# Start-up adaLN modulation units: new split between the vector and tensor engines, quarter-by-quarter ring loads, double-buffered accumulator

A Trainium2 kernel in raw Bass, reviewed for correctness before it was run.

## The reference

~~~python
import jax, jax.numpy as jnp
from jax import lax
import numpy as np
D_MODEL = 2048
BATCH = 1
SEQ = 256
DEPTH = 2
N_MIXERS = 2
N_HEADS = 16
HEAD_DIM = D_MODEL // N_HEADS
Q_BLOCK = 128
CONV_WIDTH = 3
D_FF = 4 * D_MODEL
N_MOD = 6
RMS_EPS = 1e-6
FORGET_BIAS_CENTER = 3.0
kernel_name = 'fox_shortconv_hybrid_adaln'
def rmsnorm(x, gain):
    xf = x.astype(jnp.float32)
    inv = lax.rsqrt(jnp.mean(xf * xf, axis=-1, keepdims=True) + RMS_EPS)
    return (xf * inv).astype(x.dtype) * gain
def modulate(h, shift, scale):
    return h * (1.0 + scale[:, None, :]) + shift[:, None, :]
def fox_attention(q, k, v, log_f):
    B, H, S, Dh = q.shape
    nb = S // Q_BLOCK
    F = jnp.cumsum(log_f.astype(jnp.float32), axis=-1)
    q_blocks = q.reshape(B, H, nb, Q_BLOCK, Dh).transpose(2, 0, 1, 3, 4)
    F_blocks = F.reshape(B, H, nb, Q_BLOCK).transpose(2, 0, 1, 3)
    k_pos = jnp.arange(S)
    scale = HEAD_DIM ** -0.5
    def one_block(args):
        blk, q_i, F_i = args
        s = jnp.einsum('bhqd,bhkd->bhqk', q_i, k).astype(jnp.float32) * scale
        s = s + F_i[..., :, None] - F[..., None, :]
        q_pos = blk * Q_BLOCK + jnp.arange(Q_BLOCK)
        causal = k_pos[None, :] <= q_pos[:, None]
        s = jnp.where(causal, s, -jnp.inf)
        p = jax.nn.softmax(s, axis=-1)
        return jnp.einsum('bhqk,bhkd->bhqd', p.astype(v.dtype), v)
    out = lax.map(one_block, (jnp.arange(nb), q_blocks, F_blocks))
    return out.transpose(1, 2, 0, 3, 4).reshape(B, H, S, Dh)
def fox_mixer(h, w_in, b_f, w_out):
    B, S, D = h.shape
    proj = h @ w_in
    q, k, v, f_logit = jnp.split(proj, [D, 2 * D, 3 * D], axis=-1)
    to_heads = lambda t: t.reshape(B, S, N_HEADS, HEAD_DIM).transpose(0, 2, 1, 3)
    log_f = jax.nn.log_sigmoid((f_logit + b_f).astype(jnp.float32)).transpose(0, 2, 1)
    o = fox_attention(to_heads(q), to_heads(k), to_heads(v), log_f)
    o = o.transpose(0, 2, 1, 3).reshape(B, S, D)
    return o @ w_out
def short_conv_mixer(h, w_in, conv_w, w_out):
    S = h.shape[1]
    proj = h @ w_in
    b_gate, c_gate, u = jnp.split(proj, 3, axis=-1)
    u = c_gate * u
    u_pad = jnp.pad(u, ((0, 0), (CONV_WIDTH - 1, 0), (0, 0)))
    y = sum(conv_w[tap] * u_pad[:, tap:tap + S, :] for tap in range(CONV_WIDTH))
    return (b_gate * y) @ w_out
def sq_relu_mlp(h, w_up, w_down):
    return jnp.square(jax.nn.relu(h @ w_up)) @ w_down
def setup_inputs(seed: int = 0) -> dict:
    key = jax.random.key(seed)
    ks = jax.random.split(key, 16)
    D = D_MODEL
    n_fox = (DEPTH + 1) // 2
    n_conv = DEPTH // 2
    nrm = lambda k, shape, fan_in, mult=1.0: jax.random.normal(k, shape, jnp.float32) * (mult * fan_in ** -0.5)
    return {
        'x': jax.random.normal(ks[0], (BATCH, SEQ, D), jnp.float32),
        'c': jax.random.normal(ks[1], (BATCH, D), jnp.float32),
        'ada_w': nrm(ks[2], (DEPTH, D, N_MOD * D), D, 0.5),
        'ada_b': 0.01 * jax.random.normal(ks[3], (DEPTH, N_MOD * D), jnp.float32),
        'norm_mix': 1.0 + 0.02 * jax.random.normal(ks[4], (DEPTH, D), jnp.float32),
        'norm_mlp': 1.0 + 0.02 * jax.random.normal(ks[5], (DEPTH, D), jnp.float32),
        'fox_w_in': nrm(ks[6], (n_fox, D, 3 * D + N_HEADS), D),
        'fox_b_f': FORGET_BIAS_CENTER + 0.1 * jax.random.normal(ks[7], (n_fox, N_HEADS), jnp.float32),
        'fox_w_out': nrm(ks[8], (n_fox, D, D), D),
        'conv_w_in': nrm(ks[9], (n_conv, D, 3 * D), D),
        'conv_w': nrm(ks[10], (n_conv, CONV_WIDTH, D), CONV_WIDTH),
        'conv_w_out': nrm(ks[11], (n_conv, D, D), D),
        'mlp_w_up': nrm(ks[12], (DEPTH, D, D_FF), D),
        'mlp_w_down': nrm(ks[13], (DEPTH, D_FF, D), D_FF),
        'final_norm': 1.0 + 0.02 * jax.random.normal(ks[14], (D,), jnp.float32),
    }
def reference(x, c, ada_w, ada_b, norm_mix, norm_mlp, fox_w_in, fox_b_f, fox_w_out,
              conv_w_in, conv_w, conv_w_out, mlp_w_up, mlp_w_down, final_norm):
    c_act = jax.nn.silu(c)
    for i in range(DEPTH):
        mod = c_act @ ada_w[i] + ada_b[i]
        sh_mix, sc_mix, g_mix, sh_mlp, sc_mlp, g_mlp = jnp.split(mod, N_MOD, axis=-1)
        h = modulate(rmsnorm(x, norm_mix[i]), sh_mix, sc_mix)
        j = i // N_MIXERS
        if i % N_MIXERS == 0:
            mix = fox_mixer(h, fox_w_in[j], fox_b_f[j], fox_w_out[j])
        else:
            mix = short_conv_mixer(h, conv_w_in[j], conv_w[j], conv_w_out[j])
        x = x + g_mix[:, None, :] * mix
        h = modulate(rmsnorm(x, norm_mlp[i]), sh_mlp, sc_mlp)
        x = x + g_mlp[:, None, :] * sq_relu_mlp(h, mlp_w_up[i], mlp_w_down[i])
    return rmsnorm(x, final_norm)
_drawn_inputs = setup_inputs
def setup_inputs(seed=0):
    import zlib
    import numpy as np
    out = dict(_drawn_inputs(seed))
    spreads = {}
    factors = {'norm_mix': 4.547, 'norm_mlp': 4.27, 'fox_b_f': 64.0, 'final_norm': 7.657}
    for name, (base, spread) in spreads.items():
        noise = np.random.default_rng([zlib.crc32(name.encode()), seed]).standard_normal(out[name].shape)
        drawn = base * np.exp(spread * noise) if base else spread * noise
        out[name] = __import__('jax').numpy.asarray(drawn.astype(out[name].dtype))
    for name, factor in factors.items():
        out[name] = (out[name] * factor).astype(out[name].dtype)
    return out
~~~

## The kernel before

This version passed the check below.

Parts that the change does not touch are left out, as marked.

~~~python
from contextlib import ExitStack
import concourse.bass as bass
from concourse import mybir
F32 = mybir.dt.float32
F32R = mybir.dt.float32r
ACT = mybir.ActivationFunctionType
ALU = mybir.AluOpType
AX = mybir.AxisListType
P = 128
D = 2048
T = 256
H = 16
DH = D // H
FF = 4 * D
NMOD = 6
EPS = 1e-6
SCALE = float(DH) ** -0.5
MASKED = -1.0e30
KC = D // P
TT = T // P
NU = 512
NB = NU // P
NG = D // NU
QK = 4
NQ = KC // QK
EK = 2
NE = KC // EK
WR = 4
SLICES = FF // D
NROW = NMOD * KC
VROWS = 96
U_QKV = 0
U_OUT0 = U_QKV + 3 * NG
U_MLP0 = U_OUT0 + NG
U_CONV = U_MLP0 + 2 * NG * SLICES
U_OUT1 = U_CONV + 3 * NG
U_MLP1 = U_OUT1 + NG
U_END = U_MLP1 + 2 * NG * SLICES
A_START = 2 * NG
A_MLP0 = A_START + U_MLP0
A_CONV = A_MLP0 + NG * SLICES
A_END = 2 * NMOD * NG
RING = 8
A_TE = A_START // 2
def build(nc, x, c, ada_w, ada_b, norm_mix, norm_mlp, fox_w_in, fox_b_f, fox_w_out,
          conv_w_in, conv_w, conv_w_out, mlp_w_up, mlp_w_down, final_norm, out):
    ctx = ExitStack()
    with ctx:
        def sb(name, shape, dt=F32):
            return ctx.enter_context(nc.sbuf_tensor(name, shape, dt))
        def sem(name):
            return ctx.enter_context(nc.semaphore(name))
        with nc.sbuf_tensor("start_ring", [P, RING, QK, NU], F32) as start_ring:
            pass
        h = sb("h", [P, KC, 2, T], F32R)
        mid = sb("mid", [P, KC, 2, T], F32R)
        with ExitStack() as shared:
            def early(name, shape, dt=F32):
                return shared.enter_context(nc.sbuf_tensor(name, shape, dt))
            xrow = early("xrow", [P, TT, D])
            vrow = early("vrow", [VROWS, 4, P])
            upto = early("upto", [P, TT, T])
            wf = early("wf", [P, KC, H])
            wf_hi = early("wf_hi", [P, KC, H], F32R)
            wf_lo = early("wf_lo", [P, KC, H], F32R)
        with ExitStack() as shared:
            var = early("var", [P, T])
            inv = early("inv", [P, T])
            newton = early("newton", [P, T])
            squares = early("squares", [P, NQ, T])
        with ExitStack() as shared:
            conv_b = shared.enter_context(nc.sbuf_tensor("conv_b", [P, NB, T], F32))
            conv_c = shared.enter_context(nc.sbuf_tensor("conv_c", [P, NB, T], F32))
            conv_u = shared.enter_context(nc.sbuf_tensor("conv_u", [P, NB, T + 2], F32))
            conv_y = shared.enter_context(nc.sbuf_tensor("conv_y", [P, NB, T], F32))
# ... lines 76 to 80 left out
        xT = sb("xT", [P, KC, T])
        raw = sb("raw", [P, NQ, QK, NU])
        ada_raw = sb("ada_raw", [P, 2, QK, NU])
        w_hi = sb("w_hi", [P, WR, EK, NU], F32R)
        w_lo = sb("w_lo", [P, WR, EK, NU], F32R)
        acc = sb("acc", [P, 2, NU])
        scratch = sb("scratch", [P, 2, NB * T])
        tmp = scratch[:, 0, :].rearrange("p (j t) -> p j t", j=NB)
# ... lines 89 to 94 left out
        causal = sb("causal", [P, P], F32R)
        ones = sb("ones", [P, P])
        ones_r = sb("ones_r", [P, P], F32R)
        vcol = sb("vcol", [P, 4, VROWS])
        ca = sb("ca", [P, KC])
        ce = sb("ce", [P, 2, KC])
        mod = sb("mod", [P, 2 * NROW])
        gain = sb("gain", [P, KC])
        bf = sb("bf", [P, H])
# ... lines 104 to 110 left out
        row_max = sb("row_max", [P, TT, NB])
        exp_bias = sb("exp_bias", [P, TT, NB])
        row_sum = sb("row_sum", [P, TT, NB])
        row_inv = sb("row_inv", [P, TT, NB])
        nf_dram = nc.dram_tensor("nf_dram", (2, H, T), F32, kind="Internal").ap()
        ps = ctx.enter_context(nc.psum_tensor("ps", [P, 8, NU], F32))
        C_COL = vcol[:, 0, 0:KC]
        MIX_GAIN = [vcol[:, 0, KC * (1 + l):KC * (2 + l)] for l in range(2)]
        MLP_GAIN = [vcol[:, 0, KC * (3 + l):KC * (4 + l)] for l in range(2)]
        FINAL = vcol[:, 0, KC * 5:KC * 6]
        ada_bias = vcol[:, 1:3, :].rearrange("p a n -> p (a n)")
        taps = vcol[:, 3, 0:3 * KC]
        x_arrived = sem("x_arrived")
        vec_arrived = sem("vec_arrived")
        wf_arrived = sem("wf_arrived")
        start_arrived = [sem(f"start_arrived{i}") for i in range(RING)]
        raw_arrived = [sem(f"raw_arrived{i}") for i in range(NQ)]
        ada_arrived = [sem(f"ada_arrived{i}") for i in range(2)]
        nf_arrived = sem("nf_arrived")
        nf_stored = sem("nf_stored")
        out_written = sem("out_written")
        const_ready = sem("const_ready")
        vec_turned = sem("vec_turned")
        vec_ready = sem("vec_ready")
        c_exp = sem("c_exp")
        c_step = sem("c_step")
        x_turned = sem("x_turned")
        hi_ready = sem("hi_ready")
        split_ready = sem("split_ready")
        split_used = sem("split_used")
        half_ready = sem("half_ready")
        evacuated = sem("evacuated")
        ada_steps = sem("ada_steps")
        ada_summed = sem("ada_summed")
        mod_ready = sem("mod_ready")
        squared = sem("squared")
        var_ready = sem("var_ready")
        conv_zero = sem("conv_zero")
        reduced = sem("reduced")
# ... lines 150 to 191 left out
        def pair(e):
            return scratch[:, (e // 2) % 2, NU * (e % 2):NU * (e % 2 + 1)].rearrange("p (k t) -> p k t", k=EK)
        def ds(start, size):
            return bass.ds(start, size)
        def quarter(w, row0, q, col, width=NU):
            return w.rearrange("(k p) n -> p k n", p=P)[:, ds(row0 + QK * q, QK), ds(col, width)]
        def ada_quarter(a_layer, n, q):
            return quarter(ada_w[a_layer], 0, q, NU * n)
        @block.sync
        def _(sp):
# ... lines 202 to 210 left out
            sp.dma_start(bf[:, :], fox_b_f.broadcast_to([P, H])).then_inc(wf_arrived, 16)
            def unit(u, w, row0, col):
                for q in range(NQ):
                    sp.wait_ge(split_ready, NE * u + 2 * q + 2)
                    sp.dma_start(raw[:, q], quarter(w, row0, q, col)).then_inc(raw_arrived[q], 16)
            def mlp(l, base):
                with sp.Fori(0, SLICES) as s:
                    for n in range(NG):
                        unit(base + 2 * NG * s + n, mlp_w_up[l], 0, D * s + NU * n)
                    for n in range(NG):
                        unit(base + 2 * NG * s + NG + n, mlp_w_down[l], KC * s, NU * n)
            with sp.Fori(0, NG) as g:
                for part in range(3):
                    unit(U_QKV + 3 * g + part, fox_w_in[0], 0, D * part + NU * g)
            with sp.Fori(0, NG) as n:
                unit(U_OUT0 + n, fox_w_out[0], 0, NU * n)
            mlp(0, U_MLP0)
            with sp.Fori(0, NG) as g:
                for part in range(3):
                    unit(U_CONV + 3 * g + part, conv_w_in[0], 0, D * part + NU * g)
            with sp.Fori(0, NG) as n:
                unit(U_OUT1 + n, conv_w_out[0], 0, NU * n)
            mlp(1, U_MLP1)
            for m in range(NG):
                sp.wait_ge(out_copied0, m + 1)
                sp.wait_ge(out_copied1, m + 1)
                sp.dma_start(out[0].rearrange("(a p) n -> p a n", p=P)[:, :, NU * m:NU * (m + 1)],
                             raw[:, m, 0:TT, :]).then_inc(out_written, 16)
            sp.wait_ge(out_written, 16 * NG)
        @block.gpsimd
        def _(pool):
            for n in range(RING):
                pool.dma_start(start_ring[:, n], ada_quarter(0, n // NQ, n % NQ)).then_inc(start_arrived[n], 16)
            pool.memset(ident[:, :], 0.0).then_inc(const_ready, 1)
            pool.memset(ident_r[:, :].bitcast(F32), 0.0).then_inc(const_ready, 1)
            pool.memset(causal[:, :].bitcast(F32), 0.0).then_inc(const_ready, 1)
            pool.memset(upto[:, :, :], 1.0).then_inc(const_ready, 1)
            pool.memset(ones[:, :], 1.0).then_inc(const_ready, 1)
            pool.memset(ones_r[:, :].bitcast(F32), 1.0).then_inc(const_ready, 1)
            pool.memset(nf_row[:, :, :].bitcast(F32), 0.0).then_inc(const_ready, 1)
            pool.wait_ge(const_ready, 7)
            for m in (ident, ident_r):
                pool.affine_select(out=m[:, :], in_=m[:, :].bitcast(F32), compare_op=ALU.not_equal, fill=1.0,
                                   base=0, pattern=[[-1, P]], channel_multiplier=1).then_inc(const_ready, 1)
            pool.affine_select(out=causal[:, :], in_=causal[:, :].bitcast(F32), compare_op=ALU.is_ge, fill=MASKED,
                               base=0, pattern=[[-1, P]], channel_multiplier=1).then_inc(const_ready, 1)
            for a in range(TT):
                pool.affine_select(out=upto[:, a, :], in_=upto[:, a, :], compare_op=ALU.is_ge, fill=0.0,
                                   base=-P * a, pattern=[[1, T]], channel_multiplier=-1).then_inc(const_ready, 1)
            with pool.Fori(1, A_START * NQ // RING) as r:
                for n in range(RING):
                    if n < NQ:
                        pool.wait_ge(ada_steps, KC * (r - 1) + QK * (n + 1))
                    else:
                        pool.wait_ge(ada_summed, 2 * r)
                    pool.dma_start(start_ring[:, n], ada_quarter(0, (RING // NQ) * r + n // NQ, n % NQ)
                                   ).then_inc(start_arrived[n], 16)
            def ada_units(layer, first, a0, a1):
                with pool.Fori(a0, a1) as a:
                    for q in range(NQ):
                        if first is None or q >= 2:
                            pool.wait_ge(ada_steps, KC * (a - A_TE) + QK * (q - 1))
                        pool.dma_start(ada_raw[:, q % 2], ada_quarter(layer, a - NMOD * NG * layer, q)
                                       ).then_inc(ada_arrived[q % 2], 16)
            ada_units(0, 1, A_START, A_START + 1)
            ada_units(0, None, A_START + 1, NMOD * NG)
            ada_units(1, None, NMOD * NG, A_END)
        @block.tensor
        def _(pe):
            mm = nc.tensor.matmul
            def multiply(u, par, rhs, ada=None, tokens_out=False, ready=None, after=None):
                pe.wait_ge(evacuated, u + 1)
                for e in range(NE):
                    pe.wait_ge(split_ready, NE * u + e + NE + 1)
                    if ready is not None:
                        ready(e)
                    for kk in range(EK):
                        k = EK * e + kk
                        hi, lo = w_hi[:, e % WR, kk, :], w_lo[:, e % WR, kk, :]
                        if tokens_out:
                            for a in range(TT):
                                o = ps[:, NB * par + a, :]
                                xh, xl = rhs[:, k, 0, P * a:P * (a + 1)], rhs[:, k, 1, P * a:P * (a + 1)]
                                mm(o, xh, hi, start=(k == 0), stop=False)
                                mm(o, xl, hi, start=False, stop=False)
                                last = mm(o, xh, lo, start=False, stop=(k == KC - 1))
                        else:
                            for j in range(NB):
                                cols = slice(P * j, P * (j + 1))
                                mm(ps[:, NB * par + j, :], hi[:, cols], rhs[:, k, :, :].rearrange("p s t -> p (s t)"),
                                   start=(k == 0), stop=False)
                                last = mm(ps[:, NB * par + j, 0:T], lo[:, cols], rhs[:, k, 0, :],
                                          start=False, stop=(k == KC - 1))
                    last.then_inc(split_used, 1)
                    if e == NE // 2 - 1 and ada is not None:
                        pe.wait_ge(evacuated, u + 2)
                        ada_sum(*ada, NB * par + NB - 1 if tokens_out else NB * (1 - par))
                    if after is not None and e in after:
                        after[e]()
            def ada_sum(a, slot, bank):
                pe.wait_ge(ada_steps, KC * (a - A_TE + 1))
                for j in range(NB):
                    last = mm(ps[:, bank, j:j + 1], acc[:, slot, P * j:P * (j + 1)], ones[:, 0:1],
                              start=True, stop=True)
                last.then_inc(ada_summed, 1)
            def norm_sum(i):
                for m in range(NQ):
                    pe.wait_ge(reduced, (NQ, 2 * NQ, NQ * (2 + SLICES), NQ * (3 + SLICES),
                                         NQ * (3 + 2 * SLICES))[i] - NQ + m + 1)
                    last = mm(ps[:, 0, 0:T], ones[:, :], squares[:, m, :], start=(m == 0), stop=(m == NQ - 1))
                    last.then_inc(normed, 1)
            pe.wait_ge(const_ready, 12)
            pe.wait_ge(vec_arrived, 16 * 7)
            for i in range(4):
                rows = 3 * KC if i == 3 else VROWS
                last = nc.tensor.transpose(ps[:, 7, VROWS * i:VROWS * i + rows], vrow[0:rows, i, :], ident[0:rows, 0:rows])
            last.then_inc(vec_turned, 1)
            pe.wait_ge(x_arrived, 16)
            for half in range(2):
                if half == 1:
                    pe.wait_ge(vec_ready, 1)
                for k in range(8):
                    for a in range(TT):
                        last = nc.tensor.transpose(
                            ps[:, NB * half + k // 2, T * (k % 2) + P * a:T * (k % 2) + P * (a + 1)],
                            xrow[:, a, P * (8 * half + k):P * (8 * half + k + 1)], ident[:, :])
                last.then_inc(x_turned, 1)
            pe.wait_ge(evacuated, 2)
            norm_sum(0)
            pe.wait_ge(var_ready, 1)
            with pe.Fori(0, A_START // 2) as r:
                pe.wait_ge(ada_steps, KC * r + KC)
                pe.wait_ge(mod_ready, 2 * r)
                for j in range(NB):
                    last = mm(ps[:, 0, j:j + 1], acc[:, 0, P * j:P * (j + 1)], ones[:, 0:1], start=True, stop=True)
                last.then_inc(ada_summed, 1)
                pe.wait_ge(c_step, 4)
                for k in range(KC):
                    slot = NQ + k // QK
                    if k % QK == 0:
                        pe.wait_ge(start_arrived[slot], 16 * r + 16)
                    for j in range(NB):
                        last = mm(ps[:, NB + j, 0:1], start_ring[:, slot, k % QK, P * j:P * (j + 1)], ca[:, k:k + 1],
                                  start=(k == 0), stop=(k == KC - 1))
                last.then_inc(ada_summed, 1)
            def h_chunks(i):
                return lambda e: pe.wait_ge(h_ready, NE * i + e + 1)
            def mid_chunks(sem, n):
                return lambda e: e % 2 or pe.wait_ge(sem, n + e // 2 + 1)
            pe.wait_ge(h_ready, NE)
            pe.wait_ge(f_lo, 1)
            for a in range(TT):
                for k in range(KC):
                    o = ps[:, NB + 1, H * a:H * (a + 1)]
                    xh, xl = h[:, k, 0, P * a:P * (a + 1)], h[:, k, 1, P * a:P * (a + 1)]
                    mm(o, xh, wf_hi[:, k, :], start=(k == 0), stop=False)
                    mm(o, xl, wf_hi[:, k, :], start=False, stop=False)
                    last = mm(o, xh, wf_lo[:, k, :], start=False, stop=(k == KC - 1))
            last.then_inc(f_done, 1)
            def forget_sums():
                pe.wait_ge(f_step, 3)
                pe.wait_ge(evacuated, 3)
                for a in range(TT):
                    mm(ps[0:H, 1, 0:T], log_f[:, a, :], upto[:, a, :], start=(a == 0), stop=(a == TT - 1))
                for b in range(TT):
                    for a in range(TT):
                        last = mm(ps[:, 2, H * b:H * (b + 1)], upto[:, a, P * b:P * (b + 1)], log_f[:, a, :],
                                  start=(a == 0), stop=(a == TT - 1))
                last.then_inc(f_done, 1)
            def scores(g, s_bank):
                pe.wait_ge(qkv_ready, 2 * g + 2)
                pe.wait_ge(nf_arrived, 16 * g + 16)
                for j in range(NB):
                    for b in range(TT):
                        n = P * (b + 1)
                        o = ps[:, s_bank + j, P * b:P * b + n]
                        qh, ql = qs[:, j, 0, P * b:P * (b + 1)], qs[:, j, 1, P * b:P * (b + 1)]
                        mm(o, qh, ks[:, j, 0, 0:n], start=True, stop=False)
                        mm(o, qh, ks[:, j, 1, 0:n], start=False, stop=False)
                        mm(o, ql, ks[:, j, 0, 0:n], start=False, stop=False)
                        mm(o, ones_r[:, :], nf_row[:, j, 0:n], start=False, stop=False)
                        last = mm(o[:, n - P:n], ident_r[:, :], causal[:, :], start=False, stop=True)
                last.then_inc(scores_done, 1)
            def turn(g, s_bank):
# ... lines 395 to 412 left out
            def mod_read(a):
                pe.wait_ge(mod_ready, a + 1)
            for g in range(NG):
                u = 3 * g
# ... lines 417 to 483 left out
        def _(act):
            op = nc.scalar.activation
            def split(u, e, first=False):
                if e % 2 == 0:
                    act.wait_ge(raw_arrived[e // 2], 16 * u + 16)
                if not first:
                    act.wait_ge(split_used, NE * u + e - WR + 1)
                op(w_hi[:, e % WR], raw[:, e // 2, EK * (e % 2):EK * (e % 2 + 1)], ACT.Copy).then_inc(hi_ready, 1)
            def body(u, evac, more=True, after=None):
                for i, (du, e) in enumerate(((0, 4), (0, 6), (1, 0), (1, 2))):
                    if du == 0 or more:
# ... lines 495 to 499 left out
                evac()
            def half(u, par, scale=1.0, n_red=NQ):
                act.wait_ge(evacuated, u + 2)
                act.wait_ge(reduced, n_red)
                op(tmp, ps[:, NB * par:NB * (par + 1), T:2 * T], ACT.Copy, scale=scale).then_inc(half_ready, 1)
            def residual(u, par, gate0, k, n_res):
# ... lines 506 to 510 left out
                act.wait_ge(added, n_res + 1)
                op(tmp, xT[:, ds(k, NB), :], ACT.Square).then_inc(squared, 1)
            act.wait_ge(vec_ready, 1)
            op(ce[:, 0, :], C_COL, ACT.Exp, scale=-1.0).then_inc(c_exp, 1)
            act.wait_ge(evacuated, 2)
            for m in range(NQ):
                act.wait_ge(reduced, m)
                op(tmp, xT[:, QK * m:QK * (m + 1), :], ACT.Square).then_inc(squared, 1)
            act.wait_ge(norm_step, 1)
            op(inv[:, :], newton[:, :], ACT.Sqrt).then_inc(root_ready, 1)
# ... lines 521 to 524 left out
            def root(i):
                act.wait_ge(norm_step, 5 * i + 1)
                op(inv[:, :], newton[:, :], ACT.Sqrt).then_inc(root_ready, 1)
            def norm(i, out_norm=False):
                if i:
                    root(i)
# ... lines 531 to 588 left out
            for n in range(NG):
                body(U_OUT0 + n, lambda: residual(U_OUT0 + n, n % 2, 2 * KC, NB * n, n),
                     after=None if n else {1: lambda: round_attn(NG - 1, NB + 2)})
            def mlp_slice(s, base, l, last=False):
                for n in range(NG):
                    u = base + 2 * NG * s + n
# ... lines 595 to 607 left out
            with act.Fori(0, NG // 2) as r:
                for i in range(2):
                    g = 2 * r + i
                    for t in range(3):
                        pos = 3 * i + t
                        u = U_CONV + 6 * r + pos
                        def evac():
                            half(u, pos % 2, n_red=NQ + NG * (1 + SLICES))
                            if t == 2:
                                act.wait_ge(conv_in, g + 1)
                                act.wait_ge(conv_ready, g)
                                for j in range(NB):
                                    last = op(conv_y[:, j, :], conv_u[:, j, 0:T], ACT.Copy, scale=taps[:, ds(NB * g + j, 1)])
                                last.then_inc(conv_tap, 1)
                                act.wait_ge(conv_gated, g + 1)
                                op(mid[:, ds(NB * g, NB), 0, :], conv_y[:, :, :], ACT.Copy).then_inc(conv_hi, 1)
                        body(u, evac)
            for n in range(NG):
                body(U_OUT1 + n, lambda: residual(U_OUT1 + n, n % 2, NROW + 2 * KC, NB * n, NG * (1 + SLICES) + n))
            norm(3)
            with act.Fori(0, SLICES - 1) as s:
                mlp_slice(s, U_MLP1, 1)
            mlp_slice(SLICES - 1, U_MLP1, 1, last=True)
            norm(4, out_norm=True)
            for m in range(NG):
                act.wait_ge(out_turned, m + 1)
                op(raw[:, m, 0, :], ps[:, NB + 2 * (m % 2), :], ACT.Copy).then_inc(out_copied0, 1)
        @block.vector
        def _(dve):
            v = nc.vector
            def split(u, e):
                dve.wait_ge(hi_ready, NE * u + e + 1)
                v.tensor_tensor(w_lo[:, e % WR], raw[:, e // 2, EK * (e % 2):EK * (e % 2 + 1)],
                                w_hi[:, e % WR].bitcast(F32), ALU.subtract).then_inc(split_ready, 1)
            def ada_add(steps, slot, q, src):
                for kk in range(QK):
                    k = QK * q + kk
                    if k == 0:
                        v.tensor_scalar(acc[:, slot, :], src[:, kk, :], ca[:, 0:1], None, ALU.mult).then_inc(ada_steps, 1)
                    else:
                        dve.wait_ge(ada_steps, steps + k)
                        v.scalar_tensor_tensor(acc[:, slot, :], src[:, kk, :], ca[:, k:k + 1], acc[:, slot, :],
                                               ALU.mult, ALU.add).then_inc(ada_steps, 1)
            def ada_store(a, bank, per_bank=False):
                dve.wait_ge(ada_summed, a + 1)
                sums = ps[:, bank:bank + NB, 0] if per_bank else ps[:, bank, 0:NB]
                v.tensor_tensor(mod[:, ds(NB * a, NB)], sums, ada_bias[:, ds(NB * a, NB)],
                                ALU.add).then_inc(mod_ready, 1)
            def body(u, evac, ada=None, store=None, more=True, after=None, ada_q=(0, 1, 2, 3), ada_first=False):
                for i, (du, e) in enumerate(((0, 4), (0, 6), (1, 0), (1, 2))):
                    if du == 0 or more:
                        split(u + du, e)
                        split(u + du, e + 1)
                    if after is not None and i in after and not (ada_first and i == 0):
                        after[i]()
                    if i == 1 and store is not None:
                        ada_store(*store)
                    if ada is not None and ada_q[i] is not None:
                        a, slot = ada
                        q = ada_q[i]
                        if q == 0:
                            dve.wait_ge(ada_summed, a - 1)
                        dve.wait_ge(ada_arrived[q % 2], 16 * (2 * (a - A_START) + q // 2 + 1))
                        ada_add(KC * (a - A_TE), slot, q, ada_raw[:, q % 2])
                    if ada_first and i == 0:
                        after[i]()
                evac()
            def whole(u, par, dst, scale=1.0, n_half=None, used=()):
# ... lines 676 to 678 left out
                if scale == 1.0:
                    v.tensor_tensor(dst, ps[:, NB * par:NB * (par + 1), 0:T], tmp, ALU.add).then_inc(evacuated, 1)
                else:
                    v.scalar_tensor_tensor(dst, ps[:, NB * par:NB * (par + 1), 0:T], scale, tmp,
                                           ALU.mult, ALU.add).then_inc(evacuated, 1)
            def residual(u, par, k, slot, n_half, n_res, used=()):
                whole(u, par, fsum, n_half=n_half, used=((added, n_res),) + used)
                dve.wait_ge(gated, n_res + 1)
                v.tensor_tensor(xT[:, ds(k, NB), :], xT[:, ds(k, NB), :], fsum, ALU.add).then_inc(added, 1)
                dve.wait_ge(squared, NQ + n_res + 1)
                reduce_squares(slot)
            def reduce_squares(m):
                v.tensor_reduce(squares[:, m, :], tmp.rearrange("p k t -> p t k"), AX.X, ALU.add).then_inc(reduced, 1)
            def inverse_rms(i):
                dve.wait_ge(normed, NQ * i + NQ)
                v.tensor_scalar(var[:, :], ps[:, 0, 0:T], 1.0 / D, EPS, ALU.mult, ALU.add).then_inc(var_ready, 1)
                dve.wait_ge(var_ready, i + 1)
                v.reciprocal(newton[:, :], var[:, :]).then_inc(norm_step, 1)
                dve.wait_ge(root_ready, i + 1)
                v.tensor_tensor(newton[:, :], inv[:, :], inv[:, :], ALU.mult).then_inc(norm_step, 1)
                dve.wait_ge(norm_step, 5 * i + 2)
                v.tensor_tensor(newton[:, :], newton[:, :], var[:, :], ALU.mult).then_inc(norm_step, 1)
                dve.wait_ge(norm_step, 5 * i + 3)
                v.tensor_scalar(newton[:, :], newton[:, :], -0.5, 1.5, ALU.mult, ALU.add).then_inc(norm_step, 1)
                dve.wait_ge(norm_step, 5 * i + 4)
                v.tensor_tensor(inv[:, :], inv[:, :], newton[:, :], ALU.mult).then_inc(norm_step, 1)
                dve.wait_ge(norm_step, 5 * i + 5)
            v.memset(gain[:, :], 0.0).then_inc(split_ready, NE)
            dve.wait_ge(vec_turned, 1)
            v.tensor_copy(vcol[:, 0:3, :], ps[:, 7, 0:3 * VROWS].rearrange("p (a n) -> p a n", a=3)).then_inc(c_step, 1)
            v.tensor_copy(vcol[:, 3, 0:3 * KC], ps[:, 7, 3 * VROWS:3 * VROWS + 3 * KC]).then_inc(vec_ready, 1)
            dve.wait_ge(c_exp, 1)
            dve.wait_ge(c_step, 1)
            v.tensor_scalar(ce[:, 1, :], ce[:, 0, :], 1.0, None, ALU.add).then_inc(c_step, 1)
            dve.wait_ge(c_step, 2)
            v.reciprocal(ce[:, 0, :], ce[:, 1, :]).then_inc(c_step, 1)
            dve.wait_ge(c_step, 3)
            v.tensor_tensor(ca[:, :], C_COL, ce[:, 0, :], ALU.mult).then_inc(c_step, 1)
            dve.wait_ge(c_step, 4)
            def start_add(r):
                for q in range(NQ):
                    dve.wait_ge(start_arrived[q], 16 * r + 16)
                    ada_add(KC * r, 0, q, start_ring[:, q])
            start_add(0)
            for half in range(2):
                dve.wait_ge(x_turned, half + 1)
                v.tensor_copy(xT[:, 8 * half:8 * (half + 1), :],
                              ps[:, NB * half:NB * (half + 1), :].rearrange("p b (k t) -> p (b k) t", k=2)
                              ).then_inc(evacuated, 1)
            for m in range(NQ):
                dve.wait_ge(squared, m + 1)
                reduce_squares(m)
            inverse_rms(0)
            ada_store(0, 0)
            ada_store(1, NB, True)
            with dve.Fori(1, A_START // 2) as r:
                start_add(r)
                ada_store(2 * r, 0)
                ada_store(2 * r + 1, NB, True)
            dve.wait_ge(f_split, 1)
            v.tensor_tensor(wf_lo[:, :, :], wf[:, :, :], wf_hi[:, :, :].bitcast(F32), ALU.subtract).then_inc(f_lo, 1)
            for e in range(WR):
                split(0, e)
            def norm(i, gains=None, shift0=None, n_mod=None):
                if gains is not None:
                    dve.wait_ge(mod_ready, n_mod)
                    v.scalar_tensor_tensor(gain[:, :], mod[:, shift0 + KC:shift0 + 2 * KC], 1.0, gains,
                                           ALU.add, ALU.mult).then_inc(gain_ready, 1)
                    dve.wait_ge(gain_ready, i + 1)
                if i:
                    inverse_rms(i)
                inv_all = inv[:, :].rearrange("p (o t) -> p o t", o=1).broadcast_to([P, EK, T])
                for e in range(NE):
                    if e >= WR:
                        dve.wait_ge(*((out_turned, e // 2 - 1) if gains is None else (h_ready, NE * i + e - WR + 1)))
                    v.tensor_tensor(pair(e), xT[:, EK * e:EK * (e + 1), :], inv_all, ALU.mult).then_inc(scaled, 1)
                    if gains is not None and e:
                        low(i, e - 1)
                    dve.wait_ge(scaled, NE * i + e + 1)
                    for j in range(EK):
                        k = EK * e + j
                        if gains is None:
                            v.tensor_scalar(pair(e)[:, j, :], pair(e)[:, j, :], vcol[:, 0, 5 * KC + k:5 * KC + k + 1],
                                            None, ALU.mult).then_inc(modulated, 1)
                        else:
                            v.tensor_scalar(pair(e)[:, j, :], pair(e)[:, j, :], gain[:, k:k + 1],
                                            mod[:, shift0 + k:shift0 + k + 1], ALU.mult, ALU.add).then_inc(modulated, 1)
                if gains is not None:
                    low(i, NE - 1)
                    dve.wait_ge(h_ready, NE * (i + 1))
            def low(i, e):
                dve.wait_ge(h_hi, NE * i + e + 1)
                v.tensor_tensor(h[:, EK * e:EK * (e + 1), 1, :], pair(e), h[:, EK * e:EK * (e + 1), 0, :].bitcast(F32),
                                ALU.subtract).then_inc(h_ready, 1)
            norm(0, MIX_GAIN[0], 0, A_START)
            dve.wait_ge(f_done, 1)
            v.tensor_tensor(fz[:, :, :], ps[:, NB + 1, 0:TT * H].rearrange("p (a h) -> p a h", a=TT),
                            bf[:, :].rearrange("p (o h) -> p o h", o=1).broadcast_to([P, TT, H]), ALU.add).then_inc(f_step, 1)
            dve.wait_ge(f_step, 1)
            v.scalar_tensor_tensor(fe[:, :, :], fz[:, :, :], -1.0, fz[:, :, :], ALU.mult, ALU.min).then_inc(f_step, 1)
# ... lines 779 to 785 left out
            def maxima(g, s_bank):
# ... lines 787 to 792 left out
                dve.wait_ge(f_rows, 2)
                v.tensor_tensor(row_max[:, :, :], row_max[:, :, :], f_g, ALU.add).then_inc(max_step, 1)
                dve.wait_ge(max_step, 4 * g + 3)
                v.tensor_tensor(exp_bias[:, :, :], f_g, row_max[:, :, :], ALU.subtract).then_inc(max_step, 1)
# ... lines 797 to 838 left out
            for n in range(NG):
                u = U_OUT0 + n
                body(u, lambda: residual(u, n % 2, NB * n, n, u - NG + 1, n),
                     (u + A_START, n % 2), (u + A_START - 1, NB * ((n + 1) % 2)),
                     after=None if n else {1: lambda: low_attn(NG - 1, NB + 2)})
            def mlp_slice(s, base, l, adas, last=False):
                n_hid = SLICES * NG * l + NG * s
                n_add = NG * (1 + l) + n_hid
# ... lines 847 to 870 left out
            with dve.Fori(0, NG // 2) as r:
                for i in range(2):
                    g = 2 * r + i
                    for t in range(3):
# ... lines 875 to 877 left out
                        def evac():
                            whole(u, pos % 2, (conv_b[:, :, :], conv_c[:, :, :], fsum)[t], n_half=u - NG + 1)
                            if t == 2:
# ... lines 881 to 884 left out
                                for tap in (1, 2):
                                    for j in range(NB):
                                        v.scalar_tensor_tensor(
                                            conv_y[:, j, :], conv_u[:, j, tap:tap + T], taps[:, ds(KC * tap + NB * g + j, 1)],
                                            conv_y[:, j, :], ALU.mult, ALU.add).then_inc(conv_step, 1)
                                    dve.wait_ge(conv_step, 2 * NB * g + NB * tap)
                                v.tensor_tensor(conv_y[:, :, :], conv_b[:, :, :], conv_y[:, :, :], ALU.mult).then_inc(conv_gated, 1)
                                dve.wait_ge(conv_hi, g + 1)
                                v.tensor_tensor(mid[:, ds(NB * g, NB), 1, :], conv_y[:, :, :],
                                                mid[:, ds(NB * g, NB), 0, :].bitcast(F32), ALU.subtract).then_inc(conv_ready, 1)
                        body(u, evac, (a, t % 2) if t < 2 else None, (a - 1, NB * ((pos + 1) % 2)) if t else None)
            for n in range(NG):
# ... lines 897 to 906 left out
_INS = ['x', 'c', 'ada_w', 'ada_b', 'norm_mix', 'norm_mlp', 'fox_w_in', 'fox_b_f', 'fox_w_out', 'conv_w_in',
        'conv_w', 'conv_w_out', 'mlp_w_up', 'mlp_w_down', 'final_norm']
def kernel(**inputs):
# ... lines 910 to 915 left out
    for name in _INS:
        a = _np.ascontiguousarray(inputs[name])
        arrays[f"in_{name}_dram"] = a
        args.append(nc.dram_tensor(f"in_{name}_dram", a.shape, _mybir.dt.from_np(a.dtype), kind="ExternalInput").ap())
    args.append(nc.dram_tensor("out_dram", (1, T, D), F32, kind="ExternalOutput").ap())
# ... lines 921 to 924 left out
~~~

## The change

The first eight adaLN column units must finish before the first norm can be modulated. The change moves from an even split to three vector-engine units and one tensor-engine unit in every round of four. Ring slots are refilled one quarter at a time, and the new semaphore `start_used` frees the tensor-engine slots. Two accumulator slots and separate PSUM banks for each sum let the additions, the ones-matmul sums, the loads and the first inverse RMS overlap.

~~~diff
--- before.py
+++ after.py
@@ -39,10 +39,13 @@
 A_START = 2 * NG
 A_MLP0 = A_START + U_MLP0
 A_CONV = A_MLP0 + NG * SLICES
 A_END = 2 * NMOD * NG
-RING = 8
-A_TE = A_START // 2
+RING = 2 * NQ
+ROUNDS = A_START // 4
+A_VE = [0, 1, 3]
+A_PE = 2
+A_TE = ROUNDS
 def build(nc, x, c, ada_w, ada_b, norm_mix, norm_mlp, fox_w_in, fox_b_f, fox_w_out,
           conv_w_in, conv_w, conv_w_out, mlp_w_up, mlp_w_down, final_norm, out):
     ctx = ExitStack()
     with ctx:
@@ -125,8 +128,9 @@
         wf_arrived = sem("wf_arrived")
         start_arrived = [sem(f"start_arrived{i}") for i in range(RING)]
         raw_arrived = [sem(f"raw_arrived{i}") for i in range(NQ)]
         ada_arrived = [sem(f"ada_arrived{i}") for i in range(2)]
+        start_used = sem("start_used")
         nf_arrived = sem("nf_arrived")
         nf_stored = sem("nf_stored")
         out_written = sem("out_written")
         const_ready = sem("const_ready")
@@ -238,10 +242,22 @@
                              raw[:, m, 0:TT, :]).then_inc(out_written, 16)
             sp.wait_ge(out_written, 16 * NG)
         @block.gpsimd
         def _(pool):
-            for n in range(RING):
-                pool.dma_start(start_ring[:, n], ada_quarter(0, n // NQ, n % NQ)).then_inc(start_arrived[n], 16)
+            def start_load(r, q, ve):
+                unit = 4 * r + (A_VE[q // NQ] if ve else A_PE)
+                slot = q % NQ + (0 if ve else NQ)
+                if ve and (r or q >= NQ):
+                    pool.wait_ge(ada_steps, QK * (3 * NQ * r + q - NQ + 1))
+                elif not ve and r:
+                    pool.wait_ge(start_used, NQ * (r - 1) + q + 1)
+                pool.dma_start(start_ring[:, slot], ada_quarter(0, unit, q % NQ)).then_inc(start_arrived[slot], 16)
+            def start_round(r, part):
+                for p in part:
+                    start_load(r, p, False)
+                    for q in range(3 * p, 3 * p + 3):
+                        start_load(r, q, True)
+            start_round(0, range(0, 1))
             pool.memset(ident[:, :], 0.0).then_inc(const_ready, 1)
             pool.memset(ident_r[:, :].bitcast(F32), 0.0).then_inc(const_ready, 1)
             pool.memset(causal[:, :].bitcast(F32), 0.0).then_inc(const_ready, 1)
             pool.memset(upto[:, :, :], 1.0).then_inc(const_ready, 1)
@@ -256,16 +272,11 @@
                                base=0, pattern=[[-1, P]], channel_multiplier=1).then_inc(const_ready, 1)
             for a in range(TT):
                 pool.affine_select(out=upto[:, a, :], in_=upto[:, a, :], compare_op=ALU.is_ge, fill=0.0,
                                    base=-P * a, pattern=[[1, T]], channel_multiplier=-1).then_inc(const_ready, 1)
-            with pool.Fori(1, A_START * NQ // RING) as r:
-                for n in range(RING):
-                    if n < NQ:
-                        pool.wait_ge(ada_steps, KC * (r - 1) + QK * (n + 1))
-                    else:
-                        pool.wait_ge(ada_summed, 2 * r)
-                    pool.dma_start(start_ring[:, n], ada_quarter(0, (RING // NQ) * r + n // NQ, n % NQ)
-                                   ).then_inc(start_arrived[n], 16)
+            start_round(0, range(1, NQ))
+            for r in range(1, ROUNDS):
+                start_round(r, range(NQ))
             def ada_units(layer, first, a0, a1):
                 with pool.Fori(a0, a1) as a:
                     for q in range(NQ):
                         if first is None or q >= 2:
@@ -336,24 +347,29 @@
                             xrow[:, a, P * (8 * half + k):P * (8 * half + k + 1)], ident[:, :])
                 last.then_inc(x_turned, 1)
             pe.wait_ge(evacuated, 2)
             norm_sum(0)
-            pe.wait_ge(var_ready, 1)
-            with pe.Fori(0, A_START // 2) as r:
-                pe.wait_ge(ada_steps, KC * r + KC)
-                pe.wait_ge(mod_ready, 2 * r)
+            def start_sum(r, i):
+                pe.wait_ge(ada_steps, KC * (3 * r + i + 1))
+                if r:
+                    pe.wait_ge(mod_ready, 4 * (r - 1) + A_VE[i] + 1)
                 for j in range(NB):
-                    last = mm(ps[:, 0, j:j + 1], acc[:, 0, P * j:P * (j + 1)], ones[:, 0:1], start=True, stop=True)
-                last.then_inc(ada_summed, 1)
-                pe.wait_ge(c_step, 4)
-                for k in range(KC):
-                    slot = NQ + k // QK
-                    if k % QK == 0:
-                        pe.wait_ge(start_arrived[slot], 16 * r + 16)
-                    for j in range(NB):
-                        last = mm(ps[:, NB + j, 0:1], start_ring[:, slot, k % QK, P * j:P * (j + 1)], ca[:, k:k + 1],
-                                  start=(k == 0), stop=(k == KC - 1))
-                last.then_inc(ada_summed, 1)
+                    last = mm(ps[:, 1 + i, j:j + 1], acc[:, (3 * r + i) % 2, P * j:P * (j + 1)], ones[:, 0:1],
+                              start=True, stop=True)
+                last.then_inc(ada_summed, 2 if i == 2 else 1)
+            pe.wait_ge(c_step, 4)
+            for r in range(ROUNDS):
+                if r:
+                    pe.wait_ge(mod_ready, 4 * (r - 1) + A_PE + 1)
+                for q in range(NQ):
+                    pe.wait_ge(start_arrived[NQ + q], 16 * r + 16)
+                    for k in range(QK * q, QK * (q + 1)):
+                        for j in range(NB):
+                            last = mm(ps[:, NB + j, 0:1], start_ring[:, NQ + q, k % QK, P * j:P * (j + 1)],
+                                      ca[:, k:k + 1], start=(k == 0), stop=(k == KC - 1))
+                    last.then_inc(start_used, 1)
+                    if q > 0:
+                        start_sum(r, q - 1)
             def h_chunks(i):
                 return lambda e: pe.wait_ge(h_ready, NE * i + e + 1)
             def mid_chunks(sem, n):
                 return lambda e: e % 2 or pe.wait_ge(sem, n + e // 2 + 1)
@@ -647,12 +663,11 @@
                     else:
                         dve.wait_ge(ada_steps, steps + k)
                         v.scalar_tensor_tensor(acc[:, slot, :], src[:, kk, :], ca[:, k:k + 1], acc[:, slot, :],
                                                ALU.mult, ALU.add).then_inc(ada_steps, 1)
-            def ada_store(a, bank, per_bank=False):
+            def ada_store(a, bank):
                 dve.wait_ge(ada_summed, a + 1)
-                sums = ps[:, bank:bank + NB, 0] if per_bank else ps[:, bank, 0:NB]
-                v.tensor_tensor(mod[:, ds(NB * a, NB)], sums, ada_bias[:, ds(NB * a, NB)],
+                v.tensor_tensor(mod[:, ds(NB * a, NB)], ps[:, bank, 0:NB], ada_bias[:, ds(NB * a, NB)],
                                 ALU.add).then_inc(mod_ready, 1)
             def body(u, evac, ada=None, store=None, more=True, after=None, ada_q=(0, 1, 2, 3), ada_first=False):
                 for i, (du, e) in enumerate(((0, 4), (0, 6), (1, 0), (1, 2))):
                     if du == 0 or more:
@@ -714,28 +729,44 @@
             v.reciprocal(ce[:, 0, :], ce[:, 1, :]).then_inc(c_step, 1)
             dve.wait_ge(c_step, 3)
             v.tensor_tensor(ca[:, :], C_COL, ce[:, 0, :], ALU.mult).then_inc(c_step, 1)
             dve.wait_ge(c_step, 4)
-            def start_add(r):
+            def start_add(r, i):
+                n = 3 * r + i
+                if n >= 2:
+                    dve.wait_ge(ada_summed, 4 * ((n - 2) // 3) + A_VE[(n - 2) % 3] + 1)
                 for q in range(NQ):
-                    dve.wait_ge(start_arrived[q], 16 * r + 16)
-                    ada_add(KC * r, 0, q, start_ring[:, q])
-            start_add(0)
+                    dve.wait_ge(start_arrived[q], 16 * n + 16)
+                    ada_add(KC * n, n % 2, q, start_ring[:, q])
+            def start_store(r, i):
+                ada_store(4 * r + A_VE[i], 1 + i)
+            def start_store_pe(r):
+                dve.wait_ge(start_used, NQ * r + NQ)
+                a = 4 * r + A_PE
+                v.tensor_tensor(mod[:, NB * a:NB * (a + 1)], ps[:, NB:2 * NB, 0], ada_bias[:, NB * a:NB * (a + 1)],
+                                ALU.add).then_inc(mod_ready, 1)
+            start_add(0, 0)
             for half in range(2):
                 dve.wait_ge(x_turned, half + 1)
                 v.tensor_copy(xT[:, 8 * half:8 * (half + 1), :],
                               ps[:, NB * half:NB * (half + 1), :].rearrange("p b (k t) -> p (b k) t", k=2)
                               ).then_inc(evacuated, 1)
             for m in range(NQ):
                 dve.wait_ge(squared, m + 1)
                 reduce_squares(m)
-            inverse_rms(0)
-            ada_store(0, 0)
-            ada_store(1, NB, True)
-            with dve.Fori(1, A_START // 2) as r:
-                start_add(r)
-                ada_store(2 * r, 0)
-                ada_store(2 * r + 1, NB, True)
+            for r in range(ROUNDS):
+                if r:
+                    start_add(r, 0)
+                    start_store_pe(r - 1)
+                    start_store(r - 1, 2)
+                start_add(r, 1)
+                if r == 0:
+                    inverse_rms(0)
+                start_store(r, 0)
+                start_add(r, 2)
+                start_store(r, 1)
+            start_store_pe(ROUNDS - 1)
+            start_store(ROUNDS - 1, 2)
             dve.wait_ge(f_split, 1)
             v.tensor_tensor(wf_lo[:, :, :], wf[:, :, :], wf_hi[:, :, :].bitcast(F32), ALU.subtract).then_inc(f_lo, 1)
             for e in range(WR):
                 split(0, e)
~~~

## The check

The check is the build for the chip, then a run in the instruction-level simulator with its race detector on. The run must end, and the outputs must be finite and agree with the reference within bounds. The ways it can end:

A. it passes
B. a data race: two accesses to the same memory (SBUF, PSUM or DRAM) that nothing orders, a PSUM bank conflict among them
C. a semaphore race: a wait that different increments can meet, or an increment or clear that is not ordered with a wait and can change what the wait sees
D. deadlock or hang: instructions wait on each other for ever, whether the build finds the cycle, the simulator stops, or the run times out
E. NaN or inf turns up in an output or on the way
F. wrong values: finite, but they differ from the reference by more than the check allows
G. a read of memory that was never written or still holds another tile's data, or an access out of bounds
H. the build refuses the kernel: no space, an operand or instruction that the hardware rules do not allow, or a check of the builder such as low-precision accumulation
I. the chip stops the program with an error

## The review, before the run

**Constants.** `ROUNDS` = 2. The vector engine takes units 0, 1, 3, 4, 5, 7 and PE takes 2 and 6. `A_TE` = 2 is the PE unit count, so unit 8 starts at `KC * (a - A_TE)` = 96 steps. Six vector units of 16 steps give exactly 96. The visible later users (`ada_units`, `ada_sum`, `body`) all go through `A_TE`. For example, unit 8 waits for 100 before its third quarter and 112 before its sum.

**Ring slots 0–3.** Let Q = 12r + q. The previous tenant is quarter Q−4, which is finished at 4(Q−3) steps. `QK * (3 * NQ * r + q - NQ + 1)` is that number. The first four loads have no earlier tenant. Each slot receives six loads, and `start_arrived[q]` is waited at 16n+16 for n = 0..5. A refill is issued only after the reader waited for the previous load, so no two loads in flight share a semaphore.

**Ring slots 4–7.** Each gets two loads. The refill waits `start_used` ≥ q+1, which PE raises after the last matmul of that quarter. PE waits 16r+16.

**Accumulator.** Unit n uses slot n % 2. `start_add` for n = 2..5 waits `ada_summed` ≥ 1, 2, 4, 5, which are the sums of n−2 = 0, 1, 2, 3 (units 0, 1, 3, 4). PE reads `acc[:, (3 * r + i) % 2, ...]` after `KC * (3 * r + i + 1)` steps.

**`ada_summed`.** The increments are 1, 1, 2 per round, giving 1, 2, 4, 5, 6, 8. The stores of units 0, 1, 3, 4, 5, 7 wait exactly these values. The increment of 2 skips unit 2, which is guarded by `start_used` ≥ 4r+4 instead. A multi-step increment already exists in the `split_ready, NE` memset. The phase ends at 8, as later code expects.

**`mod_ready`.** DVE stores units 0, 1, 2, 3, 4, 5, 6, 7 in that order, so the count identifies the unit. PE's round-1 waits are 3 for banks 4–7, then 1, 2, 4 for banks 1–3. Each covers the matching DVE read.

**PSUM.** Bank 0 holds `norm_sum(0)`. Dropping `pe.wait_ge(var_ready, 1)` is safe because the sums moved to `ps[:, 1 + i, ...]`. PE next reaches bank 0 behind `pe.wait_ge(h_ready, NE)`, and `h_ready` follows `inverse_rms(0)` on DVE. The long accumulation in banks 4–7 is interrupted by `start_sum`, but that touches only banks 1–3, so its `start=True` cannot clear open groups. Transposed x data in all banks was evacuated before (`evacuated` ≥ 2).

**Deadlock, the least trusted place.** Pool issues both streams in order, so a blocked vector load holds back a PE load.
- Round-0 PE quarter 3 sits behind Q = 8, which needs 20 steps. `start_add(0, 1)` supplies them and needs only Q = 4..7, gated at 4..16 by `start_add(0, 0)`.
- `inverse_rms(0)` needs `normed` ≥ 4, which PE issues before its ring loop.
- `start_add(0, 2)` needs Q = 8..11, gated at ≤ 32 steps, and `ada_summed` ≥ 1. PE gives that after its quarter 1.
- PE round 1 waits `mod_ready` ≥ 3, after `start_add(1, 0)`. That needs Q = 12..15 (≤ 48 steps) and PE loads gated by `start_used` ≤ 2, all available from round 0.
- Q = 20 needs 68, from `start_add(1, 1)`. Q = 23 needs 80, also from it. The last sum needs 96. No cycle remains.

**Aliasing.** `start_ring` shares 64 KiB with `h` and `mid`. Before `norm(0)`, DVE has waited `start_used` ≥ 8 and `ada_summed` ≥ 8, so all ring reads precede the first `h` write. The size is unchanged at `RING` = 8.

**Reads and numerics.** `ca` is covered by `c_step` ≥ 4 on both engines, and `ada_bias` by `c_step` ≥ 1. Column offsets use `unit`, and `mod` is indexed by the same unit number. Arithmetic stays fp32, and only which engine sums which unit changes.

**Build.** One semaphore is added. The `per_bank` argument is gone, and its visible callers went with it.

Chances: A 91%, B 3%, C 1%, D 2%, E 0.5%, F 1%, G 0.5%, H 1%, I 0%.

Forecast: A.

## The result

The version passed the check.

## Which parts matter

Each of these was run through the same check:

- the change without its part at lines 242 to 267 (from `for n in range(RING):`) of the kernel before: failed with a data race ("RaceCondition: Single-core race (core 0) / WRITE(start_ring) without proper synchronization with prior op READ(start_ring) which is PE instruction #97, but this WRITE is only synchronized with PE instructions through #96. The current op is SDMA packets on SWDGE queue 0 (qPoolDynamic) engines 0,1,2,3,4,5,6,7,8,9,10,11,12,13,14,15 (#15 on engine 0). / Prior Instruction I-1326 :  PE Matmult wait:S[start_arrived7]>=16 out=[dt.float32@ps_set+2048:[[4096, 128], [1, 1]]] in=[dt.float32@ca_set+12:[[16, 128], [1, 1]], dt.float32@start_ring_set+14336:[[16384, 128]")
- the change without its part at lines 340 to 355 (from `pe.wait_ge(var_ready, 1)`) of the kernel before: deadlocked ("DeadlockException: Deadlock detected! / simulate(): machine quiescent with 56 timeline(s) still parked — deadlock: /   core 0 I-10401: parked on SemWait { wait: SyncWait { sync_type: semaphore, id: 103, ant_name: Some("start_arrived0"), wait_mode: sem_ge_imm, wait_value: Some(64), wait_reg: None }, receive_overhead_ns: 7 }")

## Why

Two runs with a part left out show two of the orderings that the change rests on. The rest is counted from the code.

**Ring slots 4–7.** The refill waits `pool.wait_ge(start_used, NQ * (r - 1) + q + 1)`. PE raises `start_used` on the last matmul of each quarter, so a count of q+1 in round 0 means quarter q has been read.

The run with the old Pool loader shows what a looser gate does. That loader refilled slots 4–7 on `pool.wait_ge(ada_summed, 2 * r)`, which is 2 in its first trip. In the new PE order, `ada_summed` reaches 2 at the end of `start_sum(0, 1)`, before quarter 3 of round 0 is read.

The report fits exactly. The unprotected read waits `start_arrived7>=16`, which is r = 0. It reads `ca_set+12`, which is k = 12, and ring offset 14336 = 7·4·512, which is slot 7. That matmul directly follows `start_sum(0, 1)`, and the write is ordered only through #96. Slots 4–6 had been read by then; slot 7 had not.

**Progress of the in-order Pool queue.** In code order, round 1 of the loader begins with `start_load(1, 0, False)`, which waits `start_used` ≥ 1. The vector load of quarter 12 into slot 0 comes after it. DVE reaches `start_add(1, 0)` after `start_store(0, 1)` and waits `16 * n + 16` with n = 3, which is 64. Slot 0 has three loads by then, or 48.

With the old PE part nothing raises `start_used`. Pool, earlier in the chain, holds the load, and DVE waits for it for ever. The message names that wait: `start_arrived0` with value 64. In the full version PE posts `start_used` in round 0 without needing anything from round 1, so the chain moves.

**Ring slots 0–3.** From Q = 4 on, quarter Q = 12r + q waits 4(Q−3) steps, exactly the end of quarter Q−4. A gate one quarter lower would let the DMA overwrite a quarter still being added (not run).

**Accumulator.** DVE waits `ada_summed` ≥ 1, 2, 4, 5 before units n = 2..5, so the unit two back has been summed. The store just ahead of each of these additions or earlier in the DVE queue (`start_store(0, 0)`, `start_store(0, 1)`, `start_store(0, 2)`, `start_store(1, 0)`) already waits the same count, so in this order the wait in `start_add` repeats an ordering that the stores give. With neither, DVE could overwrite a slot that PE is reading (not run).

**The increment `2 if i == 2 else 1`.** It keeps the count aligned with unit numbers: 1, 2, 4, 5, 6, 8. With plain increments of 1 the total would stop at 6, and the store of unit 7, which waits for 8, would hang (not run).

**PSUM.** The ones-matmul sums use `ps[:, 1 + i, ...]`, the PE unit uses banks 4–7, and bank 0 keeps `norm_sum(0)`. This is why `pe.wait_ge(var_ready, 1)` can go: `inverse_rms(0)` reads bank 0 while PE writes other banks. The PE unit's groups stay open across `start_sum`. By the Trainium skill's page "PSUM — Partial Sum Buffer", a first matmul clears the written-bits of its whole bank in the quadrants it writes, so the first two sums of a round, placed in banks 4–7, would have broken the open group of the bank they used (not run). Round 1 reuses banks only behind `mod_ready` ≥ 3 and then 1, 2, 4, matching the DVE store order of units 0, 1, 2, 3.

**Not settled.** No run removes the DVE part, the accumulator wait, the bank choice or the constants alone. The old loader also fetched different units and gave slots 0–3 only four loads. The race came first, so what those would have done is not shown. The first write to `h`, which shares memory with the ring, passes through lines left out above.

## On a chip

The pass says nothing of time gained on a chip. The ring loads are issued from Pool, and the Trainium skill's page "SBUF — State Buffer" says such descriptor generation can be held up by VectorE work on the shared port. How much that costs here is not shown.

## The review in hindsight

The forecast was right. The deciding steps were "The refill waits `start_used` ≥ q+1, which PE raises after the last matmul of that quarter" and the deadlock walk that noted "a blocked vector load holds back a PE load". The two runs with a part left out failed at exactly these places: slot 7 of the ring when the refill used `ada_summed`, and the Pool queue stuck ahead of quarter 12 when nothing raised `start_used`.

The review treated blocking mainly in one direction, vector loads holding PE loads. The deadlock run shows the other: a PE load that waits `start_used` holds the vector loads behind it. The review covered this with "PE loads gated by `start_used` ≤ 2, all available from round 0", so the conclusion stands.

One step was thinner than it reads. The aliasing paragraph says all ring reads precede the first `h` write because of waits on DVE. That first write is made by another engine, in lines left out above, so the last link was inferred.

## What to carry to other kernels

When a consumer's work is reordered, recheck every semaphore that frees a buffer: a count that used to mean "all four slots read" can now be reached with one slot still unread. Free each slot on an increment attached to the last instruction that reads that slot. When one in-order queue issues loads for two consumers, walk it in program order, because a gate that never opens for one consumer also starves the other. When sums are interleaved with an open accumulation group, keep them in other PSUM banks, since a first matmul clears the written-bits of its whole bank in the quadrants it writes.
